# A change to a kernel

A Trainium2 kernel in raw Bass. Each change is traced through the code before it is run; then its result is given, and at the end why.

## The inputs

From the reference program:

~~~python
D_MODEL = 2048
BATCH = 1
SEQ = 512
DEPTH = 2
DEC_BATCH = 8
DEC_SEQ = 1
PAST_LEN = 4096
PAGE_SIZE = 128
HEAD_DIM = 128
H_HG = 4
H_ML = 6
H_RT = 6
W_HG = H_HG * HEAD_DIM
W_ML = H_ML * HEAD_DIM
W_RT = H_RT * HEAD_DIM
D_MIX = W_HG + W_ML + W_RT
CONV_W = 4
HG_CHUNK = 16
CHUNK = 64
ROPE_BASE = 10000.0
EPS = 1e-6
COL_SIZES = (W_HG, W_HG, W_HG,
             W_ML, W_ML, W_ML, H_ML, H_ML,
             W_RT, W_RT, W_RT,
             D_MIX)
N_IN = sum(COL_SIZES)
kernel_name = 'hymba_hgrn2_mlstm_retnet_step'
_drawn_inputs = setup_inputs
def setup_inputs(seed: int = 0) -> dict:
    key = jax.random.key(seed)
    ks = jax.random.split(key, 24)
    def nrm(k, shape, s):
        return s * jax.random.normal(k, shape, dtype=jnp.float32)
    return {
        'x_prompt': nrm(ks[0], (BATCH, SEQ, D_MODEL), 1.0),
        'x_sample': nrm(ks[1], (DEC_BATCH, DEC_SEQ, D_MODEL), 1.0),
        'state_hgrn': nrm(ks[2], (DEPTH, DEC_BATCH, H_HG, HEAD_DIM, HEAD_DIM), 0.5),
        'state_mlstm_C': nrm(ks[3], (DEPTH, DEC_BATCH, H_ML, HEAD_DIM, HEAD_DIM), 0.5),
        'state_mlstm_n': nrm(ks[4], (DEPTH, DEC_BATCH, H_ML, HEAD_DIM), 0.5),
        'state_mlstm_m': nrm(ks[5], (DEPTH, DEC_BATCH, H_ML), 1.0),
        'state_mlstm_conv': nrm(ks[6], (DEPTH, DEC_BATCH, CONV_W - 1, 2 * W_ML), 1.0),
        'state_ret': nrm(ks[7], (DEPTH, DEC_BATCH, H_RT, HEAD_DIM, HEAD_DIM), 0.5),
        'c_prompt': nrm(ks[8], (BATCH, D_MODEL), 1.0),
        'c_sample': nrm(ks[9], (DEC_BATCH, D_MODEL), 1.0),
        'g_norm': 1.0 + nrm(ks[10], (DEPTH, D_MODEL), 0.02),
        'w_ada': nrm(ks[11], (DEPTH, D_MODEL, 3 * D_MODEL), 0.5 * D_MODEL ** -0.5),
        'b_ada': nrm(ks[12], (DEPTH, 3 * D_MODEL), 0.02),
        'w_in': nrm(ks[13], (DEPTH, D_MODEL, N_IN), D_MODEL ** -0.5),
        'hgrn_lb': nrm(ks[14], (DEPTH, W_HG), 1.0),
        'mlstm_conv_w': nrm(ks[15], (DEPTH, CONV_W, 2 * W_ML), CONV_W ** -0.5),
        'mlstm_conv_b': nrm(ks[16], (DEPTH, 2 * W_ML), 0.02),
        'mlstm_b_i': nrm(ks[17], (DEPTH, H_ML), 0.1),
        'mlstm_b_f': jnp.linspace(3.0, 6.0, H_ML, dtype=jnp.float32)[None, :] + nrm(ks[18], (DEPTH, H_ML), 0.1),
        'mlstm_skip': 1.0 + nrm(ks[19], (DEPTH, W_ML), 0.02),
        'w_gn': 1.0 + nrm(ks[20], (DEPTH, D_MIX), 0.02),
        'w_out': nrm(ks[21], (DEPTH, D_MIX, D_MODEL), D_MIX ** -0.5),
        'g_final': 1.0 + nrm(ks[22], (D_MODEL,), 0.02),
    }
def setup_inputs(seed=0):
    import zlib
    import numpy as np
    out = dict(_drawn_inputs(seed))
    spreads = {}
    factors = {'mlstm_skip': 8.0, 'w_gn': 8.0, 'g_final': 2.826}
    for name, (base, spread) in spreads.items():
        noise = np.random.default_rng([zlib.crc32(name.encode()), seed]).standard_normal(out[name].shape)
        drawn = base * np.exp(spread * noise) if base else spread * noise
        out[name] = __import__('jax').numpy.asarray(drawn.astype(out[name].dtype))
    for name, factor in factors.items():
        out[name] = (out[name] * factor).astype(out[name].dtype)
    return out
~~~

## The kernel

This version passes the check below. Parts that the changes do not touch are left out, as marked.

~~~python
from contextlib import ExitStack
import numpy as np
import concourse.bass as bass
from concourse import mybir
F32 = mybir.dt.float32
F32R = mybir.dt.float32r
U8 = mybir.dt.uint8
ALU = mybir.AluOpType
ACT = mybir.ActivationFunctionType
P = 128
DEPTH, D, T, NS, HD = 2, 2048, 512, 8, 128
KB = D // P
TOK = T + NS
HALF = TOK // 2
QUART = TOK // 4
CH = 128
NC = T // CH
H_HG, H_ML, H_RT = 4, 6, 6
NH = H_HG + H_ML + H_RT
# ... lines 20 to 25 left out
CONV_W = 4
PAD = CONV_W - 1
# ... lines 28 to 30 left out
LEVELS = 7
# ... lines 32 to 61 left out
GR = 98
KINDS = ["rt"] + ["hg"] * H_HG + ["ml"] * H_ML + ["rt"] * (H_RT - 1)
FIRST_ML = KINDS.index("ml")
BASE = {"hg": 0, "ml": H_HG, "rt": H_HG + H_ML}
# ... lines 66 to 105 left out
def program(nc, x_cols, c_cols_d, prm_d, w_tiles, wo_tiles, w_gates, ada_first, conv_cols, st_hg, st_c, st_n, st_m, st_conv, st_rt,
# ... lines 107 to 109 left out
    with ExitStack() as ctx:
        def sb(name, *shape, dt=F32):
            return ctx.enter_context(nc.sbuf_tensor(name, list(shape), dt))
        def sem(name):
            return ctx.enter_context(nc.semaphore(name))
        pj = ctx.enter_context(nc.psum_tensor("pj", [P, 4, 512], F32))
        mx = ctx.enter_context(nc.psum_tensor("mx", [P, 4, 512], F32))
        cst = sb("cst", P, N_CST)
        lmask = sb("lmask", P, LEVELS * 128, dt=U8)
        with nc.sbuf_tensor("rows", [P, 2 * KB * TOK], F32) as rows_t:
# ... lines 120 to 126 left out
        xv = sb("xv", P, 2 * (PAD + TOK) + 3 * TOK)
        x0, x1 = xv[:, 0:PAD + TOK], xv[:, PAD + TOK:2 * (PAD + TOK)]
# ... lines 129 to 143 left out
        ss2 = sb("ss", P, 2, NS, HD)
        apart = sb("apart", P, 3, 4 * 32)
        big = lev[:, 4:6, :].rearrange("p a b -> p (a b)")
# ... lines 147 to 155 left out
        cvk = sb("cvk", P, 2, PAD + NS)
        sr = sb("sr", P, 3, HD)
        sw = sb("sw", P, HD)
        gcol = sb("gcol", P, H_ML, 4, NC)
        gsb = sb("gsb", P, H_ML, NS)
# ... lines 161 to 168 left out
        gate_at = (levf[:, LEVELS * T - 512:LEVELS * T], gate_b, rope_t[:, 0:512], rope_t[:, 512:1024])
# ... lines 170 to 180 left out
        gs = sb("gs", P, H_ML, 3)
        g8 = sb("g8", H_ML, 12, NS)
        g4 = sb("g4", H_ML, 4, NC)
# ... lines 184 to 189 stand in the diff
        ident = cst[:, C_ID:C_ID + 128]
        ones = cst[:, C_ONE:C_ONE + 128]
        pair = cst[0:GR, C_PAIR:C_PAIR + 2]
# ... lines 193 to 221 left out
        taken = sem("taken")
        out_added = sem("out_added")
        head_done = sem("head_done")
        ps = {n: sem("p_" + n) for n in ("score", "tr", "u", "o", "back", "ostr")}
        vs = {n: sem("v_" + n) for n in ("qk", "a", "chain", "ss", "ho", "blk", "lev", "pred",
                                         "conv_q", "conv_k", "ls", "lsz", "r", "qd", "osc", "nrow", "kw", "d1", "var")}
        as_ = {n: sem("a_" + n) for n in ("vt", "kt", "sr", "apart", "l1", "kk", "cvk",
                                          "dt", "lg", "silu", "lgz", "z", "rs")}
        gsem = {n: sem("g_" + n) for n in ("proj", "both", "rows", "a1", "v1", "a2", "tr", "col", "v2")}
# ... lines 231 to 236 stand in the diff
        half_done = sem("half_done")
        xrow = rows_t[:, 0:4 * D].rearrange("p (b d) -> p b d", b=4)
        half_h = KB * TOK // 2
        srow = rows_t[0:NS, 2 * half_h + D:2 * half_h + 2 * D]
        piece_at = [rows_t[:, kb * TOK:kb * TOK + D] for kb in range(0, 2 * KB, 4)] + [xv[:, 0:D], spare_t[:]]
# ... lines 242 to 253 left out
        def fin_rows(i):
            return slice(0, NS if FIN[i][0] == 4 else P)
        def fin_freed(e, i):
            e.wait_ge(fin_dve if i % 2 else fin_act, i // 2 + 1)
        def scorec(l, h, x):
            per = [LEVELS + 1 if k == "hg" else 1 for k in KINDS]
            return l * sum(per) + sum(per[:h]) + x
        def fold(m):
            if m == 0:
                return t3[:, 0:T]
            if m == LEVELS:
# ... lines 265 to 283 left out
        def gate_piece(j):
            whole = (ss2[:, 1].rearrange("p s v -> p (s v)"), ss2[:, 0].rearrange("p s v -> p (s v)"), None, xv[:, 0:2 * ADA_N],
                     levf[:, 0:2 * ADA_N], levf[:, 2 * ADA_N:4 * ADA_N], levf[:, 4 * ADA_N:6 * ADA_N],
                     xv[:, 2 * (PAD + TOK):2 * (PAD + TOK) + 2 * ADA_N])[j]
            if whole is None:
# ... lines 289 to 292 left out
        def head_of(l, h):
            kind = KINDS[h]
            i = KINDS[:h].count(kind)
            return kind, i, i + l * COUNT[kind], l * NH + h, l * TILES + 4 * h
        def same_parity(g):
            l, h = divmod(g, NH)
            return sum(KINDS[x % NH] == KINDS[h] and x % 2 == g % 2 for x in range(g + 1))
        def o_ready(e, l, kb):
            if kb < LOW_FIRST:
                e.wait_ge(o_lo_first, l * LOW_FIRST + kb + 1)
            else:
# ... lines 304 to 309 stand in the diff
        @block.sync
        def _(e):
            def load(t, par, src):
# ... lines 313 to 318 left out
            def first_tiles(l, tiles=(0, 1)):
                for j in tiles:
                    e.dma_start(raw[:, 2 * j:2 * j + 2, :].rearrange("p a b -> p (a b)"),
                                column_tile(l, COLS[KINDS[0]][j])).then_inc(raw_in[j], 16)
# ... lines 323 to 330 left out
            for j in range(4):
                ks = slice(j * KB // 4, (j + 1) * KB // 4)
# ... lines 333 to 336 left out
            for p in range(FIRST_PIECES):
                first_piece(p)
                if p == 11:
                    e.dma_start(levf[:, 0:LEVELS * 128], lm_d).then_inc(lm_in, 16)
                if p == 7:
                    load(2, 0, column_tile(0, COLS[KINDS[0]][2]))
            for l in range(DEPTH):
# ... lines 344 to 348 left out
                e.dma_start(m6[:], st_m[l].rearrange("b h -> h b"), allow_slow_non_contiguous=True).then_inc(gates_in, 16)
                e.dma_start(conv_old[l], st_conv[l, :, 1:PAD, :]).then_inc(stored, 16)
                state = {"hg": (st_hg, hg_s), "ml": (st_c, c_s), "rt": (st_rt, rt_s)}
                def fetch(h):
                    kind, i, n, g, _t = head_of(l, h)
                    e.wait_ge(stored, 16 * stores_before(g - 1 if h else g))
                    e.wait_ge(head_done, g)
                    e.dma_start(ss2[:, g % 2], state[kind][0][l, :, i].rearrange("b k v -> k b v")).then_inc(state_in[g % 2], 16)
                    if kind == "ml":
                        e.dma_start(cvc2[:, g % 2].rearrange("p j r -> p (j r)"), conv_cols[l, i]).then_inc(hist_in[g % 2], 16)
                        for s in range(2):
                            e.dma_start(nr2[s:GR:32, g % 2, :], st_n[l, s::2, i, :]).then_inc(nrow_in[g % 2], 16)
                    if kind == "rt" and g:
                        e.dma_start(hc2[:, g % 2, :], hc_d[i]).then_inc(hc_in[g % 2], 16)
                def store(h):
                    kind, i, n, g, _t = head_of(l, h)
                    if h == FIRST_ML:
                        e.dma_start(m_p[l].rearrange("b h -> h b"), g4[:, 3, NC - 1:NC],
                                    allow_slow_non_contiguous=True).then_inc(stored, 16)
                        e.dma_start(m_s[l].rearrange("b h -> h b"), g8[:, 3, :],
                                    allow_slow_non_contiguous=True).then_inc(stored, 16)
                    if kind == "ml":
                        e.wait_ge(as_["cvk"], n + 1)
                        e.dma_start(conv_new[l, i], cvk[:].rearrange("p j r -> p (j r)")).then_inc(stored, 16)
                    e.wait_ge(vs["ss"], g + 1)
                    e.dma_start(state[kind][1][l, :, i].rearrange("b k v -> k b v"), ss2[:, g % 2]).then_inc(stored, 16)
                    if kind == "ml":
                        e.wait_ge(vs["nrow"], n + 1)
                        for s in range(2):
                            e.dma_start(n_s[l, s::2, i, :], nr2[s:GR:32, g % 2, :]).then_inc(stored, 16)
                        e.dma_start(n_p[l, 0, i:i + 1].rearrange("h d -> d h"), st[:, NC - 1, HD:HD + 1],
                                    allow_slow_non_contiguous=True).then_inc(stored, 16)
# ... lines 381 to 389 left out
                for h in range(NH):
# ... lines 391 to 394 left out
                    if kind == "ml":
# ... lines 396 to 401 left out
                        e.dma_start(dt[:], rows_kept[l, i, :].partition_broadcast(P)).then_inc(rows_in, 16)
                        e.dma_start(iw, rows_kept[l, H_ML + i, :].partition_broadcast(P)).then_inc(rows_in, 16)
                    load(t + 3, 1, column_tile(l, COL_Z + slot * HD))
                    if h == 0:
                        if l == 0:
                            e.wait_ge(piece_used, FIRST_PIECES)
                            e.dma_start(hc2[:, 0, :], hc_d[0]).then_inc(hc_in[0], 16)
                            c0 = COLS[KINDS[1]][0]
# ... lines 410 to 415 left out
                    def gate_load(x):
# ... lines 417 to 419 left out
                        if session == 0:
                            e.wait_ge(head_done, l * NH + FIRST_ML + 1)
# ... lines 422 to 432 left out
                    if h == FIRST_ML + H_ML - 1:
                        e.wait_ge(gate_used, l * SESSIONS[0] + SESSIONS[l])
                        e.dma_start(rope_t, rope_d).then_inc(rope_in, 16)
# ... lines 436 to 441 stand in the diff
                            load(t + 4 + j, j, column_tile(l, c0))
                        else:
                            load(t + 4 + j, j, wo_tiles[l, j])
# ... lines 445 to 448 left out
                def y_load(n):
                    if n < 2:
                        e.wait_ge(vs["qk"], (l + 1) * NH)
                    elif n < 6:
                        e.wait_ge(head_done, (l + 1) * NH + 1)
# ... lines 454 to 464 left out
                def ada_loads(first, quarters):
                    if l:
                        return first
                    upto = min(2 * sum(ada_quarter(p) < quarters for p in range(ADA_PAIRS)) + ADA_SLOTS, 2 * ADA_PAIRS)
# ... lines 469 to 549 left out
        def _(e):
# ... lines 551 to 560 left out
            def tr(out, src, n):
                return e.transpose(out, src, cst[0:n, C_ID:C_ID + n])
# ... lines 563 to 574 left out
            for l in range(DEPTH):
# ... lines 576 to 594 left out
                def gate_session(h, x):
# ... lines 596 to 598 left out
                    e.wait_ge(head_done, l * NH + h + 1)
# ... lines 600 to 644 left out
                def tile_wait(t, j, g):
                    e.wait_ge(lo_done, t + 1)
                    e.wait_ge(taken, g * 4 + (j + 1))
# ... lines 648 to 673 left out
                def by_pass(t, par, hooks):
                    e.wait_ge(hi_done, t + 1)
                    e.wait_ge(taken, 3)
# ... lines 677 to 767 left out
                def gate_rows_project():
                    e.wait_ge(head_done, l * NH + 2)
# ... lines 770 to 777 left out
                def forget_rows():
# ... lines 779 to 782 left out
                    last.then_inc(gsem["rows"], 1)
                def gate_columns():
                    e.wait_ge(gsem["v2"], l + 1)
                    e.wait_ge(head_done, l * NH + FIRST_ML)
                    for what, rows in enumerate((g_u, g_src, g_floor)):
                        for c in range(NC):
                            tr(mx[:, 1, (what * NC + c) * 8:(what * NC + c) * 8 + H_ML], rows[:, c * CH:(c + 1) * CH], H_ML)
# ... lines 790 to 793 left out
                    e.matmul(mx[:, 3, 64:64 + H_ML * NS], cst[0:H_ML, C_ONE:C_ONE + 128], g_diag[:, 64:64 + H_ML * NS],
                             start=True, stop=True).then_inc(gsem["tr"], 1)
                def hooks_of(h):
                        kind, i, n, g, t = head_of(l, h)
# ... lines 798 to 804 stand in the diff
                        def v_rows():
                            e.wait_ge(taken, ht(g, 2))
                            for c in range(NC):
                                tr(mx[:, 1, c * HD:(c + 1) * HD], v[:, c * CH:(c + 1) * CH], P)
# ... lines 809 to 815 stand in the diff
                                e.wait_ge(vs["a"], g + 1)
                            else:
                                e.wait_ge(vs["qk"], g + 1)
# ... lines 819 to 826 stand in the diff
                                e.wait_ge(taken, ht(g, 2))
                            if kind == "ml":
                                e.wait_ge(as_["dt"], n + 1)
                                e.wait_ge(vs["qd"], n + 1)
                            for c in range(NC):
                                last = e.matmul(mx[:, 0, c * CH:(c + 1) * CH], k[:, c * CH:(c + 1) * CH],
                                                q[:, c * CH:(c + 1) * CH], start=True, stop=True)
                            last.then_inc(ps["score"], 1)
                        def level_scores(vs_range):
                            def run():
                                for lv in vs_range:
                                    if lv < 0:
                                        e.wait_ge(as_["kk"], n + 1)
                                        e.wait_ge(taken, ht(g, 1))
                                    else:
                                        e.wait_ge(vs["lev"], n * LEVELS + (lv + 1))
                                    if lv >= 3:
                                        e.wait_ge(vs["pred"], n * (LEVELS + 1) + (lv - 2))
                                    bank = (lv + 1) % 4
                                    for c in range(NC):
                                        for b in range(1 if lv + 1 == LEVELS else 2):
                                            s0 = c * CH + 64 * b
                                            t0_ = s0 + 64 if lv + 1 == LEVELS else s0
                                            key = k if lv < 0 else kdec(lv)
                                            query = x1[:, PAD + t0_:PAD + t0_ + 64] if lv < 0 else qd[:, t0_:t0_ + 64]
                                            last = e.matmul(mx[64 * b:64 * b + 64, bank, 64 * c:64 * c + 64],
                                                            key[:, s0:s0 + 64], query, start=True, stop=True)
                                    last.then_inc(ps["score"], 1)
# ... lines 855 to 871 stand in the diff
                            w = HD + 1 if kind == "ml" else HD
                            for c in range(NC):
                                out = mx[:, c, 0:w]
                                last = e.matmul(out, a[:, c, :], vt[:, c, 0:w], start=True, stop=(c == 0))
                                if c:
                                    last = e.matmul(out, qd[:, c * CH:(c + 1) * CH], st[:, c - 1, 0:w], start=False, stop=True)
                            if kind == "ml":
                                for j in range(4):
                                    r = slice(32 * j, 32 * j + 2)
                                    last = e.matmul(mx[:, j, 256:512], ones[r, :], q_pairs[r, :], start=True, stop=True)
                            else:
                                qs = x1[:, PAD + T:PAD + TOK] if kind == "hg" else q[:, T:TOK]
                                for j in range(4):
                                    last = e.matmul(mx[32 * j:32 * j + 2, 3, 256:512], qs[:, 2 * j:2 * j + 2],
                                                    ss[:, 2 * j:2 * j + 2, :].rearrange("p s v -> p (s v)"),
                                                    start=True, stop=True)
                            last.then_inc(ps["o"], 1)
                        def ml_os():
# ... lines 890 to 892 left out
                            last.then_inc(ps["ostr"], 1)
                        def back():
                            e.wait_ge(vs["ho"], g + 1)
                            for c in range(NC):
                                tr(mx[:, 2, c * CH:(c + 1) * CH], ho[:, c, :], P)
                            tr(mx[:, 3, 0:GR], hos[0:GR, :], GR).then_inc(ps["back"], 1)
                        if kind == "hg":
                            own = ({}, {2: (level_scores((-1, 0)),),
                                        **{lv + 2: (level_scores((lv,)),) for lv in range(1, 6)}},
                                   {0: (level_scores((6,)),), 2: (rows,), 4: (states_u,), 7: (outputs,)})
                            return own, {5: (back,)}
                        if kind == "ml" and session_of(h, 0) >= SESSIONS[l]:
                            return ({}, {}, {2: (scores, rows), 5: (states_u,)}), {0: (outputs,), 3: (ml_os,), 7: (back,)}
                        if kind == "ml":
# ... lines 907 to 913 stand in the diff
                    if h == 1:
                        own[0][4 if g == 1 else 1] = (gate_rows_project,)
                        own[0][7 if g == 1 else 4] = (forget_rows,)
# ... lines 917 to 934 left out
                def out_part(n, part):
                    if part == 0:
# ... lines 937 to 939 left out
                        else:
                            e.wait_ge(taken, (l + 1) * NH * 4 + n + 1)
# ... lines 942 to 1028 left out
        def _(e):
            def act(out, in_, func, **kw):
                return e.activation(out, in_, func, **kw)
            e.preload_act_table_set("natural_log_exp_and_others")
            e.drain().then_inc(taken, 2)
# ... lines 1034 to 1042 left out
            def high(t, half, par, used=True):
# ... lines 1044 to 1046 left out
                act(high_of(t), raw[:, 2 * par:2 * par + 2, :].rearrange("p a b -> p (a b)"), ACT.Copy).then_inc(hi_done, 1)
            def high_o(l, kb):
                act(hh[:, kb, :], o[:, kb, :], ACT.Copy).then_inc(o_hi, 1)
            def norm(n):
# ... lines 1051 to 1056 left out
                act(t3[:], t3[:], ACT.Exp, scale=-0.5).then_inc(rs_made, 1)
            def block_take(u):
# ... lines 1059 to 1062 left out
                act((qd, dt)[u % 2][:, 0:n], mx[:, 2 + u % 2, 0:n], ACT.Copy).then_inc(block_taken, 1)
            def ada_take(n, at, banks, before):
# ... lines 1065 to 1067 left out
                act(at[n % 2][:, 0:512], banks[:, n % 2, :], ACT.Copy).then_inc(ada_taken, 1)
            for l in range(DEPTH):
# ... lines 1070 to 1092 left out
                if l:
                    e.wait_ge(lb_diff, 1)
                    act(lbc[:, 2, :], lbc[:, 2, :], ACT.Exp, scale=-1.0)
# ... lines 1096 to 1099 left out
                def gate_logs():
# ... lines 1101 to 1106 left out
                    e.wait_ge(gsem["rows"], l + 1)
                    act(g_f.rearrange("p (b t) -> p b t", b=2), mx[0:H_ML, 1:3, 0:HALF], ACT.Copy)
# ... lines 1109 to 1111 left out
                    act(g_log, g_log, ACT.Exp, scale=-1.0)
                    e.drain()
                    act(g_log, g_log, ACT.Ln, bias=1.0).then_inc(gsem["a1"], 1)
                def gate_exps():
# ... lines 1116 to 1118 left out
                    act(g_floor[:, 0:T], g_floor[:, 0:T], ACT.Exp, scale=-1.0)
                    act(g4[:, 2, :], g4[:, 2, :], ACT.Exp)
                    act(g8[:, 0:2, :], g8[:, 4:6, :], ACT.Exp)
                    act(g8[:, 2, :], g8[:, 3, :], ACT.Exp, scale=-1.0).then_inc(gsem["a2"], 1)
# ... lines 1123 to 1129 stand in the diff
                            for b in range(2):
                                cs = slice(b * HALF, (b + 1) * HALF)
                                last = act(dst[:, off + b * HALF:off + (b + 1) * HALF], src[b][:, 0:HALF],
                                           ACT.Copy, scale=scale)
                                if swapped is not None:
# ... lines 1135 to 1140 stand in the diff
                                high(t0 + 3, (t0 + 3) // 2 + 1, 1)
# ... lines 1142 to 1160 stand in the diff
                                    last = act(kt[:, c, :], mx[:, 2, c * HD:(c + 1) * HD], ACT.Copy, scale=gcol[:, i, 1, c:c + 1])
                            else:
# ... lines 1163 to 1168 stand in the diff
                            act(dst, dst, ACT.Exp, scale=-1.0)
                            e.drain()
                            return act(dst, dst, ACT.Ln, bias=1.0)
                        def silu(dst, src, name, count):
                            e.wait_ge(vs[name], n + 1)
                            log1p_exp(dst, src).then_inc(as_["lg"], 1)
                            e.wait_ge(vs["ls"], count)
                            act(dst, dst, ACT.Exp).then_inc(as_["silu"], 1)
                        if kind == "rt":
                            if g:
                                take(0, x0, PAD, swapped=t3)
# ... lines 1180 to 1186 stand in the diff
                            take(0, x0, PAD)
                            e.wait_ge(vs["r"], n + 1)
                            act(dt[:], dt[:], ACT.Exp).then_inc(as_["dt"], 1)
                            silu(t3[:], t1[:], "conv_q", 2 * n + 1)
                            take(1, x1, PAD)
                            silu(t4[:], t2[:], "conv_k", 2 * n + 2)
                            e.wait_ge(stored, 16 * stores_before(g))
                            act(cvk[:], xv[:, 0:2 * (PAD + TOK)].rearrange("p (j t) -> p j t", j=2)[:, :, T:T + PAD + NS],
                                ACT.Copy).then_inc(as_["cvk"], 1)
                            take(2, v, 0)
                            rows("ml")
                        else:
                            take(0, x0, PAD)
                            f = x0[:, PAD:PAD + TOK]
                            e.drain()
                            log1p_exp(t1[:], f).then_inc(as_["l1"], 1)
                            e.wait_ge(vs["d1"], n + 1)
                            act(t3[:], t2[:], ACT.Exp)
                            if g:
                                e.wait_ge(ps["back"], g)
                            act(k[:], t4[:], ACT.Exp, bias=lbc[:, 1, i:i + 1]).then_inc(as_["kk"], 1)
                            if h == 1:
                                gate_logs()
# ... lines 1210 to 1216 stand in the diff
                            for kb in range(12):
                                e.wait_ge(z_quarter, 3 * l + kb // 4 + 1)
                                high_o(l, kb)
                        take(3, z, 0)
                        e.drain()
                        log1p_exp(zw[:], z[:]).then_inc(as_["lgz"], 1)
# ... lines 1223 to 1228 left out
                        act(rstd[:], rstd[:], ACT.Exp, scale=-0.5).then_inc(as_["rs"], 1)
                        e.wait_ge(vs["lsz"], g + 1)
                        act(zw[:], zw[:], ACT.Exp).then_inc(as_["z"], 1)
                for h in range(NH):
                    head(h)
                e.wait_ge(head_done, (l + 1) * NH + 1)
# ... lines 1235 to 1243 left out
            for half in range(2):
# ... lines 1245 to 1252 left out
                for i in range(FIN_EARLY * half, len(FIN) if half else FIN_EARLY, 2):
                    b, r = FIN[i][0], fin_rows(i)
                    e.wait_ge(fin_t, i + 1)
                    act(fin_out(i), fin_bank(i)[r], ACT.Copy, scale=sm[r, b:b + 1]).then_inc(fin_act, 1)
        @block.vector
        def _(e):
            def tt(out, a_, b_, op):
                return e.tensor_tensor(out, a_, b_, op)
# ... lines 1261 to 1264 left out
            def bc(ap, axis, n):
                return ap.unsqueeze(axis).broadcast_to([*ap.shape[:axis], n, *ap.shape[axis:]])
# ... lines 1267 to 1282 left out
            e.sem_inc(head_done, 1)
# ... lines 1284 to 1302 left out
            for l in range(DEPTH):
# ... lines 1304 to 1331 left out
                for part, (first, count) in enumerate(FIRST_BLOCKS if l == 0 else ((0, 8), (8, 8))):
# ... lines 1333 to 1373 left out
                    if l == 0 and part == 1:
                        e.wait_ge(lm_in, 16)
                        ts(lmask[:], levf[:, 0:LEVELS * 128], 0.5, None, ALU.is_gt).then_inc(lm_taken, 1)
# ... lines 1377 to 1432 left out
                def gate_copies():
                    e.wait_ge(gsem["tr"], l + 1)
# ... lines 1435 to 1455 left out
                for h in range(NH):
# ... lines 1457 to 1461 left out
                        ss, hc, nr = ss2[:, g % 2], hc2[:, g % 2], nr2[:, g % 2]
# ... lines 1463 to 1466 left out
                        def blocks(src, dst):
                            tt(dst.rearrange("p (s d) -> p s d", s=2), bc(src, 1, 2), bc(pair, 2, HD), M)
                        def rope(j, dst, nth):
                            e.wait_ge(taken, ht(g, nth))
# ... lines 1471 to 1489 left out
                        if kind == "rt":
# ... lines 1491 to 1499 left out
                            e.drain().then_inc(vs["qk"], 1)
                            gate_sums(h)
                            e.wait_ge(ps["score"], scorec(l, h, 1))
# ... lines 1503 to 1505 left out
                        elif kind == "ml":
# ... lines 1507 to 1514 left out
                            e.wait_ge(taken, ht(g, 0))
                            e.wait_ge(hist_in[g % 2], 16 * same_parity(g))
                            conv(0, t1, "conv_q")
                            e.wait_ge(as_["lg"], 2 * n + 1)
                            log_sigmoid(t3[:], t1[:], "ls")
                            e.wait_ge(as_["silu"], 2 * n + 1)
                            tt(q[:], t1[:], t3[:], M)
                            e.wait_ge(taken, ht(g, 1))
# ... lines 1523 to 1525 left out
                            e.wait_ge(as_["lg"], 2 * n + 2)
                            log_sigmoid(t4[:], t2[:], "ls")
                            e.wait_ge(as_["silu"], 2 * n + 2)
                            stt(k[:], t2[:], SCALE, t4[:], M, M)
                            e.drain().then_inc(vs["qk"], 1)
                            gate_sums(h)
                            e.wait_ge(ps["score"], scorec(l, h, 1))
                            tt(t1[:, 0:T], mx[:, 0, :], dt[:], M)
                            e.drain().then_inc(vs["a"], 1)
                        else:
# ... lines 1536 to 1547 left out
                            e.wait_ge(as_["l1"], n + 1)
# ... lines 1549 to 1553 left out
                            e.wait_ge(as_["kk"], n + 1)
# ... lines 1555 to 1564 left out
                            e.wait_ge(taken, ht(g, 1))
                            tt(qd[:], x1[:, PAD:PAD + T], t3[:, 0:T], M)
                            e.drain().then_inc(vs["lev"], 1)
                            e.sem_inc(vs["qk"], 1)
                            for lv in range(LEVELS):
                                e.wait_ge(ps["score"], scorec(l, h, lv + 2))
                                q_step(lv + 1)
                                e.drain().then_inc(vs["lev"] if lv + 1 < LEVELS else vs["kw"], 1)
                                for x in (-1, 0) if lv == 0 else (lv,):
                                    bank = mx[:, (x + 1) % 4, 0:256].rearrange("p (c t) -> p c t", c=NC)
                                    for b in range(1 if x + 1 == LEVELS else 2):
                                        r = slice(64 * b, 64 * b + 64)
                                        if x < 0:
                                            tt(a[r, :, r], bank[r], bc(ident[r, r], 1, NC), M)
                                        elif x + 1 == LEVELS:
                                            e.tensor_copy(a[0:64, :, 64:128], bank[r])
                                        else:
                                            mk = lmask[r, 128 * x + 64 * b:128 * x + 64 * b + 64]
                                            e.copy_predicated(a[r, :, r], bc(mk, 1, NC), bank[r])
# ... lines 1584 to 1588 left out
                        if h == 3:
                            gate_diagonals()
                        def low_first(kbs):
# ... lines 1592 to 1605 stand in the diff
                            blocks(sr[0:GR, 0, :], q_pairs[0:GR, :])
# ... lines 1607 to 1612 stand in the diff
                        for c in range(NC):
                            uc = mx[:, c, 0:w]
                            if c == 0:
                                e.tensor_copy(st[:, 0, 0:w], uc)
                            else:
                                stt(st[:, c, 0:w], st[:, c - 1, 0:w], chunk_decay[:, c:c + 1], uc, M, A_)
# ... lines 1619 to 1625 stand in the diff
                            ts(kn, sr[0:GR, 1, :], gs[0:GR, i, 1:2], None, M)
                            e.drain()
                            e.wait_ge(nrow_in[g % 2], 32 * same_parity(g))
                            stt(nr[0:GR], nr[0:GR], gs[0:GR, i, 0:1], kn, M, A_)
                            e.drain().then_inc(vs["nrow"], 1)
                            e.tensor_tensor_reduce(out=t3[0:GR, 0:HD], in0=nr[0:GR], in1=sr[0:GR, 0, :], scale=1.0, scalar=0.0,
                                                   op0=M, op1=A_, accum_out=sm[0:GR, 63:64])
# ... lines 1633 to 1635 left out
                        e.wait_ge(ps["o"], g + 1)
                        if kind == "ml":
                            den, den2 = sm[:, 34:38], sm[:, 20:24]
                            tt(big.rearrange("p (j n) -> p j n", j=4), ss4, mx[:, 0:4, 256:512], M)
# ... lines 1640 to 1642 left out
                            e.reduce_sum(sm[:, 40:48], big.rearrange("p (s d) -> p s d", s=NS), axis=mybir.AxisListType.X)
# ... lines 1644 to 1646 left out
                            absolute(sm[0:GR, 63:64], sm[0:GR, 63:64])
                            e.drain()
                            e.reciprocal(den, den)
                            tt(sm[0:GR, 63:64], sm[0:GR, 63:64], gs[0:GR, i, 2:3], MAX)
                            e.drain()
                            tt(den2, den, den, M)
                            e.reciprocal(sm[0:GR, 63:64], sm[0:GR, 63:64])
                            e.drain()
                            e.wait_ge(ps["ostr"], n + 1)
# ... lines 1656 to 1683 left out
                        e.wait_ge(as_["lgz"], g + 1)
                        log_sigmoid(zw[:], z[:], "lsz")
                        e.wait_ge(as_["rs"], g + 1)
# ... lines 1687 to 1697 left out
                        e.wait_ge(as_["z"], g + 1)
                        tt(z[:], z[:], zw[:], M)
                        e.drain()
                        e.wait_ge(ps["back"], g + 1)
                        if h == 0:
                            e.wait_ge(y_saved, (l + 1) * 16)
                        dst = o[:, BASE[kind] + i, :]
# ... lines 1705 to 1717 left out
                        e.drain().then_inc(head_done, 1)
# ... lines 1719 to 1792 left out
        for which in (1, 0):
# ... lines 1794 to 1835 left out
~~~

## The check

Each version is built for the chip and then run in the instruction-level simulator with its race detector on. The run must end, and the outputs must be finite and agree with the reference within bounds. A version can fail by a data race, a semaphore race, a deadlock, NaN or inf, wrong values, a read of memory that it has not written, or a refusal by the build. The simulator fills memory that was never written with NaN and refuses most reads of bytes that still belong to an earlier tile.

## Change 1, to the kernel above

~~~diff
--- before.py
+++ after.py
@@ -184,6 +184,7 @@
         m6 = sb("m6", H_ML, NS)
         hos = sw
         y_kept = nc.dram_tensor("y_kept", [DEPTH, P, KB * TOK], F32, kind="Internal").ap()
+        v_kept = nc.dram_tensor("v_kept", [NS, HD], F32, kind="Internal").ap()
         rows_kept = nc.dram_tensor("rows_kept", [DEPTH, 2 * H_ML, T], F32, kind="Internal").ap()
         def y_tile(n):
             return (x0, x1)[n][:, 0:TOK] if n < 2 else (t1, t2, t3, t4)[n % 4][:]
@@ -231,6 +232,7 @@
         stored, rope_in = sem("stored"), sem("rope_in")
         hist_in = [sem(f"hist_in{j}") for j in range(2)]
         state_in, nrow_in, hc_in = ([sem(f"{n}{j}") for j in range(2)] for n in ("state_in", "nrow_in", "hc_in"))
+        v_saved, v_in = sem("v_saved"), sem("v_in")
         fin_n, fin_t, out_st = sem("fin_n"), sem("fin_t"), sem("out_st")
         fin_acc, fin_sum, fin_rs = sem("fin_acc"), sem("fin_sum"), sem("fin_rs")
         fin_act, fin_dve = sem("fin_act"), sem("fin_dve")
@@ -304,6 +306,8 @@
                 e.wait_ge(o_lo, l * (KB - LOW_FIRST) + kb - LOW_FIRST + 1)
         def high_of(t):
             return whi_third if t % TILES == 2 else whi[:, t % 2, :]
+        def plain_before(g):
+            return sum(KINDS[x % NH] != "ml" for x in range(g))
         def ht(g, j):
             return g * 4 + j + 3
         block = ctx.enter_context(nc.Block())
@@ -436,6 +440,11 @@
                     for j in range(2):
                         if (l, h, j) == (0, 0, 0):
                             continue
+                        if j == 1 and kind != "ml":
+                            e.wait_ge(v_saved, 16 * (plain_before(g) + 1))
+                            e.wait_ge(head_done, g + 1)
+                            e.wait_ge(ps["score"], scorec(l, h, LEVELS + 1 if kind == "hg" else 1))
+                            e.dma_start(big, v_kept.rearrange("s d -> (s d)").partition_broadcast(P)).then_inc(v_in, 16)
                         if h + 1 < NH:
                             nk, ni = KINDS[h + 1], KINDS[:h + 1].count(KINDS[h + 1])
                             c0 = COLS[nk][j] + ni * HD
@@ -798,7 +807,7 @@
                         ss, hc = ss2[:, g % 2], hc2[:, g % 2]
                         def sample_rows():
                             e.wait_ge(vs["qk"], g + 1)
-                            e.wait_ge(as_["apart"], g + 1)
+                            e.wait_ge(as_["apart"], n + 1)
                             for j, at in enumerate((1, 2, 0)):
                                 last = tr(mx[0:GR, 3, j * HD:(j + 1) * HD], apart[:, at, 0:GR], P)
                             return last
@@ -809,7 +818,8 @@
                         def k_rows():
                             kw = kdec(LEVELS) if kind == "hg" else k
                             for c in range(NC):
-                                tr(mx[:, 2, c * HD:(c + 1) * HD], kw[:, c * CH:(c + 1) * CH], P)
+                                last = tr(mx[:, 2, c * HD:(c + 1) * HD], kw[:, c * CH:(c + 1) * CH], P)
+                            return last
                         def rows():
                             if kind == "hg":
                                 e.wait_ge(vs["kw"], n + 1)
@@ -819,8 +829,10 @@
                                 if h >= FIRST_ML:
                                     e.wait_ge(gate_added, l * SESSIONS[0] + min(session_of(h, 3), SESSIONS[l]))
                             v_rows()
-                            k_rows()
-                            sample_rows().then_inc(ps["tr"], 1)
+                            last = k_rows()
+                            if kind == "ml":
+                                last = sample_rows()
+                            last.then_inc(ps["tr"], 1)
                         def scores():
                             e.wait_ge(vs["qk"], g + 1)
                             if h == 0:
@@ -855,17 +867,17 @@
                             return run
                         def states_u():
                             e.wait_ge(vs["a"], g + 1)
-                            e.wait_ge(vs["blk"], g + 1)
                             e.wait_ge(as_["vt"], g + 1)
                             e.wait_ge(as_["kt"], g + 1)
-                            e.wait_ge(as_["sr"], g + 1)
                             w = HD + 1 if kind == "ml" else HD
                             for c in range(NC):
                                 last = e.matmul(mx[:, c, 0:w], kt[:, c, :], vt[:, c, 0:w], start=True, stop=True)
-                            lhs = sw if kind == "ml" else sr[:, 1, :]
-                            for j in range(4):
-                                r = slice(32 * j, 32 * j + 2)
-                                last = e.matmul(mx[:, j, 256:512], lhs[r, :], big[r, 0:256], start=True, stop=True)
+                            if kind == "ml":
+                                e.wait_ge(vs["blk"], n + 1)
+                                e.wait_ge(as_["sr"], n + 1)
+                                for j in range(4):
+                                    r = slice(32 * j, 32 * j + 2)
+                                    last = e.matmul(mx[:, j, 256:512], sw[r, :], big[r, 0:256], start=True, stop=True)
                             last.then_inc(ps["u"], 1)
                         def outputs():
                             e.wait_ge(vs["ss"], g + 1)
@@ -907,7 +919,7 @@
                             return ({}, {}, {1: (scores, rows), 4: (states_u,), 7: (outputs,)}), {3: (ml_os,), 7: (back,)}
                         if g == 0:
                             return ({}, {}, {(2, 1): (scores, rows)}), {2: (states_u,), 4: (outputs,), 8: (back,)}
-                        return ({}, {}, {1: (scores, rows), 4: (states_u,), 7: (outputs,)}), {5: (back,)}
+                        return ({}, {}, {1: (scores, rows), 3: (states_u,), 7: (outputs,)}), {5: (back,)}
                 for h in range(NH):
                     kind, i, n, g, t = head_of(l, h)
                     own, late = hooks_of(h)
@@ -1123,7 +1135,7 @@
                 def head(h):
                         kind, i, n, g, t0 = head_of(l, h)
                         hc = hc2[:, g % 2]
-                        def take(j, dst, off, scale=1.0, swapped=None):
+                        def take(j, dst, off, scale=1.0, swapped=None, kept=None):
                             t = t0 + j
                             src = (mx[:, 0], mx[:, 1]) if (h, j) == (0, 2) else (pj[:, 2 * (j % 2)], pj[:, 2 * (j % 2) + 1])
                             e.wait_ge(tile_done, t + 1)
@@ -1135,6 +1147,8 @@
                                     act(swapped[0:64, cs], src[b][64:128, 0:HALF], ACT.Copy, scale=scale)
                                     last = act(swapped[64:128, cs], src[b][0:64, 0:HALF], ACT.Copy, scale=scale)
                             last.then_inc(taken, 1)
+                            if kept is not None:
+                                kept()
                             if h or j > 1:
                                 high(t + 2, (t + 2) // 2 + 1, j % 2)
                             elif j == (0 if l else 1):
@@ -1142,19 +1156,16 @@
                         def by_four(ap):
                             return ap.rearrange("p m (j x) -> p m j x", x=ap.shape[2] // 4)[:, :, :, 0:2]
                         def rows(scaled):
-                            if g:
-                                e.wait_ge(ps["tr"], g)
-                            e.wait_ge(taken, ht(g, 2))
-                            vqk = xv[:, 2 * (PAD + TOK):2 * (PAD + TOK) + 3 * TOK].rearrange("p (m t) -> p m t", m=3)[:, :, T:TOK]
-                            if scaled == "hg":
-                                act(by_four(apart[:, 1:2, :]), by_four(x1[:, PAD + T:PAD + TOK].unsqueeze(1)), ACT.Copy)
-                                last = act(by_four(apart[:, 0:3:2, :]), by_four(vqk[:, 0:3:2, :]), ACT.Copy)
+                            if scaled == "ml":
+                                e.wait_ge(taken, ht(g, 2))
+                                vqk = xv[:, 2 * (PAD + TOK):2 * (PAD + TOK) + 3 * TOK].rearrange("p (m t) -> p m t", m=3)[:, :, T:TOK]
+                                e.wait_ge(vs["qk"], g + 1)
+                                act(by_four(apart[:]), by_four(vqk), ACT.Copy).then_inc(as_["apart"], 1)
+                            e.wait_ge(ps["tr"], g + 1)
+                            if scaled == "ml":
+                                act(sr[0:GR], mx[0:GR, 3, 0:3 * HD].rearrange("p (j d) -> p j d", j=3), ACT.Copy).then_inc(as_["sr"], 1)
                             else:
-                                e.wait_ge(vs["qk"], g + 1)
-                                last = act(by_four(apart[:]), by_four(vqk), ACT.Copy)
-                            last.then_inc(as_["apart"], 1)
-                            e.wait_ge(ps["tr"], g + 1)
-                            act(sr[0:GR], mx[0:GR, 3, 0:3 * HD].rearrange("p (j d) -> p j d", j=3), ACT.Copy).then_inc(as_["sr"], 1)
+                                e.wait_ge(v_saved, 16 * (plain_before(g) + 1))
                             act(vt[:, :, 0:HD], mx[:, 1, :].rearrange("p (c d) -> p c d", c=NC), ACT.Copy).then_inc(as_["vt"], 1)
                             if scaled == "ml":
                                 for c in range(NC):
@@ -1163,6 +1174,11 @@
                                 last = act(kt, mx[:, 2, :].rearrange("p (c d) -> p c d", c=NC), ACT.Copy,
                                            scale=hc[:, HC_ST:HC_ST + 1] if scaled == "rt" else 1.0)
                             last.then_inc(as_["kt"], 1)
+                        def keep_v():
+                            e.wait_ge(taken, ht(g, 2))
+                            e.wait_ge(v_in, 16 * plain_before(g))
+                            e.dma_start(v_kept.rearrange("s d -> d s"), v[:, T:TOK],
+                                        allow_slow_non_contiguous=True).then_inc(v_saved, 16)
                         def log1p_exp(dst, src):
                             act(dst, src, ACT.Abs)
                             e.drain()
@@ -1180,7 +1196,7 @@
                             take(1, x1, PAD, SCALE, swapped=t4)
                             if g == 0:
                                 take(0, x0, PAD, swapped=t3)
-                            take(2, v, 0)
+                            take(2, v, 0, kept=keep_v)
                             e.wait_ge(hc_in[g % 2], 16 * same_parity(g))
                             rows("rt")
                         elif kind == "ml":
@@ -1210,7 +1226,7 @@
                             if h == 3:
                                 gate_exps()
                             take(1, x1, PAD, SCALE)
-                            take(2, v, 0)
+                            take(2, v, 0, kept=keep_v)
                             rows("hg")
                         e.wait_ge(head_done, g + 1)
                         if h + 1 == NH:
@@ -1592,14 +1608,12 @@
                             for kb in kbs:
                                 e.wait_ge(o_hi, l * KB + kb + 1)
                                 tt(hl[:, kb, :], o[:, kb, :], hh[:, kb, :].bitcast(F32), S_).then_inc(o_lo_first, 1)
-                        e.wait_ge(as_["sr"], g + 1)
                         if kind == "ml":
+                            e.wait_ge(as_["sr"], n + 1)
                             ts(sw[0:GR], sr[0:GR, 2, :], gs[0:GR, i, 1:2], None, M)
                             e.memset(vt[:, :, HD:HD + 1], 1.0)
                             blocks(sr[0:GR, 1, :], big[0:GR, 0:256])
-                        else:
-                            blocks(sr[0:GR, 2, :], big[0:GR, 0:256])
-                        e.drain().then_inc(vs["blk"], 1)
+                            e.drain().then_inc(vs["blk"], 1)
                         e.wait_ge(state_in[g % 2], (g // 2 + 1) * 16)
                         tt(ss, ss, bc(token_decay, 2, HD), M)
                         if kind == "ml":
@@ -1607,6 +1621,15 @@
                         e.drain()
                         if h + 1 == NH:
                             low_first(range(LOW_FIRST // 2))
+                        def outer():
+                            e.wait_ge(v_in, 16 * (plain_before(g) + 1))
+                            vb = big.rearrange("p (s d) -> p s d", s=NS)
+                            tt(vb, vb, bc(k[:, T:TOK], 2, HD), M)
+                            e.drain()
+                            tt(ss, ss, vb, A_)
+                            e.drain()
+                        if kind == "hg":
+                            outer()
                         e.wait_ge(ps["u"], g + 1)
                         e.wait_ge(stored, 16 * stores_before(g))
                         w = HD + 1 if kind == "ml" else HD
@@ -1619,7 +1642,10 @@
                             e.drain()
                         e.drain().then_inc(vs["chain"], 1)
                         ss4 = ss.rearrange("p (j s) v -> p j (s v)", s=2)
-                        tt(ss4, ss4, mx[:, 0:4, 256:512], A_)
+                        if kind == "ml":
+                            tt(ss4, ss4, mx[:, 0:4, 256:512], A_)
+                        elif kind == "rt":
+                            outer()
                         e.drain().then_inc(vs["ss"], 1)
                         if kind == "ml":
                             kn = t3[0:GR, HD:2 * HD]
~~~

### Trace

1. Hunks in order.
 - New DRAM `v_kept` [8,128]; new semaphores `v_saved`, `v_in`; helper `plain_before`.
 - SP: before the `j == 1` tile load of a non-ml head, a broadcast DMA `v_kept` -> `big` = `lev[:, 4:6, :]`.
 - PE: `sample_rows` runs for ml only and waits `apart` at n+1; `last` now comes from `k_rows`; `states_u` writes columns 256:512 and waits `blk` and `sr` for ml only; the rt hook moves from 4 to 3.
 - ACT: `take` gets `kept`; `rows` drops the non-ml `apart`/`sr` work and the `ps["tr"] >= g` wait, and adds a `v_saved` wait; `keep_v` DMAs `v[:, T:TOK]` out.
 - DVE: the `blk` work is ml only; `outer()` runs before `u` for hg and after the chain for rt.

2. Algebra. The old non-ml update used `lhs = sr[:, 1, :]`. `for j, at in enumerate((1, 2, 0))` puts slot 2 of `vqk` (k) into sr 1 and slot 0 (v) into sr 2, giving ss[k, s, v] += k·v. The new code makes `vb[p, s, d]` = v_kept[s, d], multiplies by `bc(k[:, T:TOK], 2, HD)` of shape [128,8,128], and adds to `ss`, also [128,8,128]. The token order is plain in both: pair j holds samples 2j and 2j+1. The old k was also unscaled (`HC_ST` scales only `kt`). `tt(ss, ss, bc(token_decay...))` and a drain come first. The values match.

3. Shapes and legality. `v[:, T:TOK]` is [128,8] and the destination "s d -> d s" is [128,8], with one-element runs and the slow flag set. 128 partitions give 16 engines about 64 elements each, far below 65,535. `big` is 2·512 = 1024 elements and v_kept flattens to 1024. The DVE operands all sit in SBUF from partition 0. The only SBUF/PSUM mix is the old ml add.

4. Counts. `plain_before(0)` = 0: keep_v waits v_in 0; SP waits v_saved 16; DVE waits v_in 16. For g=1: keep_v waits v_in 16, SP waits 32, DVE waits 32. The ml heads 5..10 add nothing: plain_before(11)=5, so keep_v waits 80 and its partners 96. For g=31: 19 before, targets 304 and 320. Only one DMA per semaphore is in flight: save n+1 waits for broadcast n, which waited for save n. The Trainium skill's DMA page requires the full 16 for landed data and warns about two DMAs sharing a semaphore; neither trouble arises.

5. Does the save read v after ACT wrote it, and before v is rewritten? `e.wait_ge(taken, ht(g, 2))` is 5 at g=0: the initial 2 plus takes 0, 1, 2. That increment sits on the last activation, so v is complete. Non-ml `rows` waits `v_saved` before vt, so head g+1's write of v comes later. Overwriting v_kept waits for `v_in`. Closed both ways.

6. Does the broadcast hit live bytes of `big`? `head_done` starts at 1, so `>= g+1` means head g-1 has finished, including its ml reads of `big`. For hg, `lev` also holds level data. `scorec(l,h,8)` covers all eight score groups (-1..6), so PE has read the level keys, and the DVE writes behind them came before through `vs["lev"]`. `q_step(7)` and `kdec(LEVELS)` run after score 8, concurrently with the DMA. Whether they touch lev 4 or 5 depends on `kdec`, `fold` and `q_step`, left out wholly or in part; the printed lines show only `t3` for fold 0 and a separate case for LEVELS. No printed conflict.

7. Other tenants of `big`: `gate_piece` has levf pieces. Session 0 waits for `head_done` l*NH+FIRST_ML+1, after the hg heads. Before the rt heads from 11 on, `gate_used` is awaited ahead of the rope load. At g=0 the mask occupies levf[0:896], while big starts at 2048. The gate sessions and the mask are closed as printed; the loads of `gate_piece` stand in lines left out.

8. Deadlock? At `j == 1`, SP has already issued tiles t+3 and t+4. The hg scores ride in own dictionaries up to tile t+3, whose `high(t + 3)` comes at take 1. The rt scores ride hook 1 of that tile. Take 2 runs `keep_v` before `high(t + 4)`, needing only its own increment and the previous `v_in`. Tile t+5 is required by `high` at take 3 and for the next head's second tile. For g=0, `states_u` rides tile t+4, which is loaded too. DVE waits for `v_in` only after its score work. ACT waits for a save that needs nobody. No cycle; left-out `store` placement is of earlier heads as far as `stores_before(g)` shows.

9. Removed waits. `states_u` for non-ml lost `as_["sr"]`; that guarded ACT's read of bank 3, which no longer exists there. Banks 1 and 2 are covered by `vt` and `kt`, banks 0 and 3 score reads by `vs["a"]`. The dropped `ps["tr"] >= g` guarded `apart`; now only ml writes it, and ACT passed the previous ml head's `ps["tr"]` in its own order. `vt` is still behind `ps["tr"] >= g+1`, which PE issues after head g-1's outputs. For non-ml heads `ps["tr"]` now rides the last k transpose; matmuls complete in program order, per the Trainium skill's TensorE page, so v rows are done as well.

10. ml counts: `apart`, `sr` and `blk` increment once per ml head, and their printed waiters use n+1, with n = i + l*COUNT. Consistent.

11. Does bank 3 columns 256:512 lose a writer? For non-ml, `states_u` used to fill all 128 partitions; now `outputs` writes only rows 32j..32j+1. If DVE reads rows 0:GR there (lines left out), the other rows hold older PSUM. After an earlier full-width use they are finite and masked. At g=0 only setup uses precede, such as `block_take`, which reads `mx[:, 2 + u % 2, 0:n]`, with n not printed. Tile 2 takes mx 0 and 1, which makes banks 2 and 3 plausible setup banks. NaN remains possible but is not shown.

12. rt order: chain, drain, `outer()` with two drains, then `vs["ss"]`. hg: `outer()` before `u`, ss done before `vs["ss"]`. PE's outputs wait on it, so ss is complete.

13. Weighing: the riskiest new access is the broadcast into `big`, closed by the `head_done` and `ps["score"]` waits apart from unprinted `kdec` and `q_step` reads and `gate_piece` loads; next come the bank 3 rows at g=0. Neither is shown to fail. The forecast is a pass, with a data race or NaN as the residue.

Verdict before the run: it passes the check (chance of passing: 68 in 100).

### Result

The version failed with a data race.

~~~text
RaceCondition: Single-core race (core 0)
READ(xv) without proper synchronization with prior op WRITE(xv) which is DVE instruction #536, but this READ is only synchronized with DVE instructions through #534.
Prior Instruction I-25139 : DVE Memset out=[dt.float32@xv_set+1174:[[2606, 128], [129, 4]]] mode=Const constant=1065353216 
Current Instruction I-5795 :  PE Matmult wait:S[a_kt]>=6 out=[dt.float32@mx_set:[[2048, 128], [1, 129]]] in=[dt.float32@xv_set+1046:[[2606, 128], [1, 129]], dt.float32@t2_set:[[520, 128], [1, 128]]] start_tensor_calc=True stop_tensor_calc=True tile_size=(128, 128) tile_position=(0, 0) 
~~~

## Trying a fix

The message pairs a PE matmul, waiting `a_kt` >= 6, with DVE memset #536 on `xv`. PE is synchronized with DVE only through #534. The reader's rows are 129 wide from offset 1046. The memset writes constant 1.0 at 1174 = 1046 + 128, stride 129. That is `vt[:, :, HD:HD + 1]`, and kt count 6 is g = 5, the first ml head, where `w` is HD + 1. The memset is followed by `e.drain().then_inc(vs["blk"], 1)`. Change 1 moved `e.wait_ge(vs["blk"], n + 1)` behind the first matmul loop of `states_u`; trace step 9 follows the lost `sr` wait but not this. The waits on `a`, `vt` and `kt` do not cover the later memset. A repair must put the ml `blk` wait before that loop; moving its block keeps non-ml heads free of it. The other printed 129-wide reader, `outputs`, waits on `vs["ss"]`, which follows the memset.

~~~diff
--- before.py
+++ after.py
@@ -870,10 +870,11 @@
                             e.wait_ge(as_["vt"], g + 1)
                             e.wait_ge(as_["kt"], g + 1)
+                            if kind == "ml":
+                                e.wait_ge(vs["blk"], n + 1)
+                                e.wait_ge(as_["sr"], n + 1)
                             w = HD + 1 if kind == "ml" else HD
                             for c in range(NC):
                                 last = e.matmul(mx[:, c, 0:w], kt[:, c, :], vt[:, c, 0:w], start=True, stop=True)
                             if kind == "ml":
-                                e.wait_ge(vs["blk"], n + 1)
-                                e.wait_ge(as_["sr"], n + 1)
                                 for j in range(4):
                                     r = slice(32 * j, 32 * j + 2)
~~~

With `blk` awaited first, every 129-wide `vt` read follows the memset and its drain. DVE reaches `blk` after `sr`, neither of which needs `ps["u"]` of the same head, so no cycle appears and no count changes. The reported matmul belongs to g = 5, so the broadcasts of the rt head 0 and the hg heads probably ran clean. What remains is a second fault at the later rt heads or in layer 1, where left-out lines reuse `lev`. A pass is likelier than not. Chance of passing: 77 in 100.

The patched version passed the check.

The run confirms that putting the `blk` wait before the loop removes the race and that no later fault appears in the simulator; the patched version was not run on a chip. The patch cures the fault and restores the old order for ml heads alone, giving up nothing that the change set out to do. The moved `sr` wait adds no order, since DVE passes `sr` before `blk`. The forecast's second fault did not appear.

## Why change 1 failed

A matmul that reads bytes of another engine must stand behind a wait on an increment that follows the write. The message demands this order, and the Trainium skill's overview says that engines run in parallel and that unsynchronised access to the same memory is a real hazard. Before the change, `e.wait_ge(vs["blk"], g + 1)` stood ahead of the whole loop and gave it.

A chip could read the column early (not run). The read starts at `2 * (PAD + TOK)`, where the v slot of `vqk` starts, so the column would hold v data and spoil the normaliser state.

The trace in hindsight. The forecast of a pass was wrong. Step 9 reviewed the waits that `states_u` lost, but only "for non-ml", and asked only about PSUM banks. Step 1 had written that it "waits `blk` and `sr` for ml only", which hid that for ml both waits had also moved below the first matmul loop. Step 10 then checked that `blk` reaches n+1 and not what it protects.

Step 5 tied the save of v only to head g+1's write. The nearer overwrite is `vt` of the same head, which shares v's bytes; the `v_saved` wait placed before the `vt` activation covers it.

The residues of step 6 (the broadcast into `big`) and step 11 (old rows in bank 3) stand unchanged in the patched version. The simulator flagged neither there.

To carry over. When a wait is moved into a branch or past an instruction, list everything the producer writes or reads before that increment, and check each instruction now ahead of the wait against the list, for the head kinds that keep the wait as well as those that lose it.
